# Choice of the matmul groups whose second and fourth Strassen-type products run as whole fp32 matmuls instead of split hi/lo passes

A Trainium2 kernel in Tile, reviewed for correctness before it was run.

## The reference

~~~python
import math
import jax, jax.numpy as jnp
from jax import lax
import numpy as np
D_MODEL = 1024
BATCH = 1
SEQ = 2048
DEPTH = 1
MEM_LEN = 256
ATT_WIDTH = D_MODEL // 2
HEAD_DIM = 64
N_ATT_HEADS = ATT_WIDTH // HEAD_DIM
CONV_WIDTH = D_MODEL - ATT_WIDTH
CONV_K = 3
DILATED_PATTERNS = ((128, 1), (512, 4), (2048, 16))
N_MEM_HEADS = 4
MEM_HEAD_DIM = D_MODEL // N_MEM_HEADS
D_FF = 4 * D_MODEL
NORM_EPS = 1e-6
NEG_INF = -1e30
IN_COLS = 3 * ATT_WIDTH + 3 * CONV_WIDTH
kernel_name = "hybrid_dilated_attn_shortconv_block"
def rms_norm(x, g):
    xf = x.astype(jnp.float32)
    y = xf * lax.rsqrt(jnp.mean(xf * xf, axis=-1, keepdims=True) + NORM_EPS)
    return (y * g.astype(jnp.float32)).astype(x.dtype)
def dilated_window_attention(q, k, v, window, dilation):
    b, s, h, e = q.shape
    steps = window // dilation
    span = steps * dilation
    s_pad = -(-s // span) * span
    nb = s_pad // span
    pad = ((0, 0), (0, s_pad - s), (0, 0), (0, 0))
    def blocks(t):
        return jnp.pad(t, pad).reshape(b, nb, steps, dilation, h, e)
    def with_prev(t):
        prev = jnp.pad(t, ((0, 0), (1, 0), (0, 0), (0, 0), (0, 0), (0, 0)))[:, :-1]
        return jnp.concatenate([prev, t], axis=2)
    qb = blocks(q)
    kk = with_prev(blocks(k))
    vv = with_prev(blocks(v))
    scale = 1.0 / math.sqrt(e)
    scores = jnp.einsum('bnqrhe,bnkrhe->bnrhqk', qb, kk).astype(jnp.float32) * scale
    i = jnp.arange(steps)[:, None]
    j = jnp.arange(2 * steps)[None, :]
    band = (j >= i) & (j <= i + steps)
    has_prev = (jnp.arange(nb) > 0)[:, None, None]
    valid = band[None] & (has_prev | (j[None] >= steps))
    scores = jnp.where(valid[None, :, None, None], scores, NEG_INF)
    lse = jax.nn.logsumexp(scores, axis=-1)
    p = jnp.exp(scores - lse[..., None]).astype(v.dtype)
    o = jnp.einsum('bnrhqk,bnkrhe->bnqrhe', p, vv)
    o = o.reshape(b, s_pad, h, e)[:, :s]
    lse = jnp.transpose(lse, (0, 1, 4, 2, 3)).reshape(b, s_pad, h)[:, :s]
    return o, lse
def short_gated_conv(bg, cg, xc, conv_w):
    u = cg * xc
    up = jnp.pad(u, ((0, 0), (CONV_K - 1, 0), (0, 0)))
    s = u.shape[1]
    conv = sum(up[:, tap:tap + s] * conv_w[tap] for tap in range(CONV_K))
    return bg * conv
def hybrid_mixer(h, w_in, conv_w, g_attn_out, g_conv_out, w_out):
    b, s, _ = h.shape
    proj = h @ w_in
    q, k, v, bg, cg, xc = jnp.split(proj, 6, axis=-1)
    q = q.reshape(b, s, N_ATT_HEADS, HEAD_DIM)
    k = k.reshape(b, s, N_ATT_HEADS, HEAD_DIM)
    v = v.reshape(b, s, N_ATT_HEADS, HEAD_DIM)
    outs, lses = [], []
    for window, dilation in DILATED_PATTERNS:
        o, lse = dilated_window_attention(q, k, v, window, dilation)
        outs.append(o)
        lses.append(lse)
    mix_w = jax.nn.softmax(jnp.stack(lses, axis=0), axis=0)
    attn = jnp.einsum('pbsh,pbshe->bshe', mix_w, jnp.stack(outs, axis=0).astype(jnp.float32))
    attn = attn.astype(h.dtype).reshape(b, s, ATT_WIDTH)
    conv = short_gated_conv(bg, cg, xc, conv_w)
    merged = jnp.concatenate([rms_norm(attn, g_attn_out), rms_norm(conv, g_conv_out)], axis=-1)
    return merged @ w_out
def memory_cross_attention(h, mem_n, w_q_mem, w_kv_mem, w_o_mem):
    b, s, _ = h.shape
    q = (h @ w_q_mem).reshape(b, s, N_MEM_HEADS, MEM_HEAD_DIM)
    kv = mem_n @ w_kv_mem
    k, v = jnp.split(kv, 2, axis=-1)
    k = k.reshape(b, MEM_LEN, N_MEM_HEADS, MEM_HEAD_DIM)
    v = v.reshape(b, MEM_LEN, N_MEM_HEADS, MEM_HEAD_DIM)
    scores = jnp.einsum('bshe,bmhe->bhsm', q, k).astype(jnp.float32) / math.sqrt(MEM_HEAD_DIM)
    p = jax.nn.softmax(scores, axis=-1).astype(v.dtype)
    o = jnp.einsum('bhsm,bmhe->bshe', p, v).reshape(b, s, D_MODEL)
    return o @ w_o_mem
def squared_relu_mlp(h, w_up, w_down):
    a = jax.nn.relu(h @ w_up)
    return (a * a) @ w_down
def setup_inputs(seed: int = 0) -> dict:
    key = jax.random.key(seed)
    ks = jax.random.split(key, 17)
    f32 = jnp.float32
    def dense(k, fan_in, shape, gain=1.0):
        return jax.random.normal(k, shape, f32) * (gain * fan_in ** -0.5)
    def gain(k, n):
        return 1.0 + 0.02 * jax.random.normal(k, (n,), f32)
    return {
        "x": jax.random.normal(ks[0], (BATCH, SEQ, D_MODEL), f32),
        "mem": jax.random.normal(ks[1], (BATCH, MEM_LEN, D_MODEL), f32),
        "g_mix": gain(ks[2], D_MODEL),
        "w_in": dense(ks[3], D_MODEL, (D_MODEL, IN_COLS)),
        "conv_w": dense(ks[4], CONV_K, (CONV_K, CONV_WIDTH)),
        "g_attn_out": gain(ks[5], ATT_WIDTH),
        "g_conv_out": gain(ks[6], CONV_WIDTH),
        "w_out": dense(ks[7], D_MODEL, (D_MODEL, D_MODEL), 0.5),
        "g_xattn": gain(ks[8], D_MODEL),
        "g_mem": gain(ks[9], D_MODEL),
        "w_q_mem": dense(ks[10], D_MODEL, (D_MODEL, D_MODEL)),
        "w_kv_mem": dense(ks[11], D_MODEL, (D_MODEL, 2 * D_MODEL)),
        "w_o_mem": dense(ks[12], D_MODEL, (D_MODEL, D_MODEL), 0.5),
        "g_mlp": gain(ks[13], D_MODEL),
        "w_up": dense(ks[14], D_MODEL, (D_MODEL, D_FF)),
        "w_down": dense(ks[15], D_FF, (D_FF, D_MODEL), 0.5),
        "g_final": gain(ks[16], D_MODEL),
    }
def reference(x, mem, g_mix, w_in, conv_w, g_attn_out, g_conv_out, w_out,
              g_xattn, g_mem, w_q_mem, w_kv_mem, w_o_mem,
              g_mlp, w_up, w_down, g_final):
    for _ in range(DEPTH):
        x = x + hybrid_mixer(rms_norm(x, g_mix), w_in, conv_w, g_attn_out, g_conv_out, w_out)
        x = x + memory_cross_attention(rms_norm(x, g_xattn), rms_norm(mem, g_mem),
                                       w_q_mem, w_kv_mem, w_o_mem)
        x = x + squared_relu_mlp(rms_norm(x, g_mlp), w_up, w_down)
    return rms_norm(x, g_final)
_drawn_inputs = setup_inputs
def setup_inputs(seed=0):
    import zlib
    import numpy as np
    out = dict(_drawn_inputs(seed))
    spreads = {}
    factors = {'g_mix': 3.424,
     'g_attn_out': 8.0,
     'g_conv_out': 8.0,
     'g_xattn': 8.0,
     'g_mem': 8.0,
     'g_mlp': 4.941,
     'g_final': 2.866}
    for name, (base, spread) in spreads.items():
        noise = np.random.default_rng([zlib.crc32(name.encode()), seed]).standard_normal(out[name].shape)
        drawn = base * np.exp(spread * noise) if base else spread * noise
        out[name] = __import__('jax').numpy.asarray(drawn.astype(out[name].dtype))
    for name, factor in factors.items():
        out[name] = (out[name] * factor).astype(out[name].dtype)
    return out
~~~

## The kernel before

This version passed the check below.

Parts that the change does not touch are left out, as marked.

~~~python
import concourse.bass as bass
from concourse import mybir
F32 = mybir.dt.float32
F32R = mybir.dt.float32r
AF = mybir.ActivationFunctionType
OP = mybir.AluOpType
AX = mybir.AxisListType
PSUM = bass.MemoryType.PSUM
T, D, FF, J = 2048, 1024, 4096, 256
KC = D // 128
NTB = T // 512
HT = 1024
EPS = 1e-6
NEG = -1e30
NPAGE, NW, NS = 20, 6, 10
def f(ap):
    return ap.bitcast(F32)
class Later:
    def __init__(self):
        self.t, self.n, self.todo = 0, 0, []
    def at(self, d, fn, *args):
        self.todo.append((self.t + d, self.n, fn, args))
        self.n += 1
    def tick(self):
        self.t += 1
        due = sorted(x for x in self.todo if x[0] <= self.t)
        self.todo = [x for x in self.todo if x[0] > self.t]
        for _, _, fn, args in due:
            fn(*args)
    def flush(self):
        while self.todo:
            self.tick()
def body(tc, a, out):
    with tc.manual_schedule():
        _body(tc, a, out)
def _body(tc, a, out):
    nc = tc.nc
    pe, dve, act, pool, sp = nc.tensor, nc.vector, nc.scalar, nc.gpsimd, nc.sync
    cp = tc.alloc_tile_pool(name="const", bufs=1)
    dp = tc.alloc_tile_pool(name="dram", bufs=1, space=bass.MemoryType.DRAM)
    mp = tc.alloc_tile_pool(name="main", bufs=1)
    pp = tc.alloc_tile_pool(name="psum", bufs=1, space=PSUM)
    lt = Later()
    later, tick = lt.at, lt.tick
    def page(shape, dt=F32):
        return mp.tile(shape, dt, name="pg", tag="pg", bufs=NPAGE)
    def w4(shape, dt=F32):
        return mp.tile(shape, dt, name="w4", tag="w4", bufs=NW)
    def s2(shape, dt=F32):
        return mp.tile(shape, dt, name="s2", tag="s2", bufs=NS)
    def bank(shape=(128, 512)):
        return pp.tile(list(shape), F32, name="ps", tag="ps", bufs=8)
    def const(name, shape):
        t = cp.tile(shape, F32, name=name)
        sp.dma_start(t, a[name])
        return t
    vd = dp.tile([3, T, 512], F32, name="vd")
    qkd = dp.tile([4, 4, 128, T], F32, name="qkd")
    bgd = dp.tile([NTB, 128, 4, 512], F32, name="bgd")
    ud = dp.tile([2, 128, 4, 512], F32, name="ud")
    cvd = dp.tile([4, 128, T], F32, name="cvd")
    atd = dp.tile([4, 128, T], F32, name="atd")
    x1d = dp.tile([KC, 128, T], F32, name="x1d")
    aqd = dp.tile([2, 2, 128, 4, 512], F32, name="aqd")
    wbd = dp.tile([2, 2, 128, 4, 512], F32, name="wbd")
    ptd = dp.tile([2, 2, 2, 128, 4, 512], F32, name="ptd")
    x2d = dp.tile([KC, 128, T], F32, name="x2d")
    memd = dp.tile([128, KC, J], F32, name="memd")
    mzd = dp.tile([4, 2, 3, 2, T], F32, name="mzd")
    btd = dp.tile([4, 3, 2, T], F32, name="btd")
    def split(hi, lo, src, eng=None):
        act.activation(hi, src, AF.Copy)
        (eng or dve).tensor_tensor(lo, src, f(hi), OP.subtract)
    def mm3(ps, items):
        n = len(items)
        for i, (wh, wl, xh, xl) in enumerate(items):
            pe.matmul(ps, wh, xh, start=i == 0, stop=False)
            pe.matmul(ps, wh, xl, start=False, stop=False)
            pe.matmul(ps, wl, xh, start=False, stop=i == n - 1)
    def rsqrt(dst, src, n, width):
        tmp = cp.tile([128, 32], F32, name="tmp", bufs=2)
        ms, s, r, t = (tmp[:, i * n:(i + 1) * n] for i in range(4))
        dve.tensor_scalar(ms, src, 1.0 / width, EPS, OP.mult, OP.add)
        act.activation(s, ms, AF.Sqrt)
        dve.reciprocal(r, s)
        dve.tensor_tensor(t, r, r, OP.mult)
        dve.tensor_tensor(t, t, ms, OP.mult)
        dve.tensor_scalar(t, t, -0.5, 1.5, OP.mult, OP.add)
        dve.tensor_tensor(dst, r, t, OP.mult)
    def rows(acc, to=None):
        n = acc.shape[1] // 128
        if to is None:
            to = cp.tile([128, 4], F32, name="rsum", bufs=3)[:, :n]
        tp = bank()[:, :n * 128]
        for j in range(n):
            pe.transpose(tp[:, j * 128:j * 128 + 128], acc[:, j * 128:j * 128 + 128], ident)
        dve.tensor_reduce(to, tp.rearrange("p (j c) -> p j c", c=128), op=OP.add, axis=AX.X)
        return to
    def rows_pe(acc):
        st = bank()
        n = acc.shape[1] // 128
        for j in range(n):
            pe.matmul(st[:, j:j + 1], acc[:, j * 128:j * 128 + 128], ones, start=True, stop=True)
        return st[:, :n]
    def bcast(r):
        rb = bank()
        n = r.shape[1]
        for j in range(n):
            pe.transpose(rb[:, j * 128:j * 128 + 128], r[:, j:j + 1].to_broadcast([128, 128]), ident)
        return rb[:, :n * 128]
    def rvec():
        return cp.tile([128, 8], F32, name="rvec", bufs=4)
    def addsq(acc, c, eng=None):
        if acc is None:
            acc = s2([128, c.shape[1]])
            act.activation(acc, c, AF.Square)
            return acc
        sq = s2([128, c.shape[1]])
        act.activation(sq, c, AF.Square)
        (eng or pool).tensor_tensor(acc, acc, sq, OP.add)
        return acc
    class Weights:
        def __init__(self, srcs, deep):
            self.srcs, self.deep, self.raw, self.hl = srcs, deep, {}, {}
        def load(self, i):
            if i >= len(self.srcs) or i in self.raw:
                return
            i -= i % 2
            t = page([128, 2, KC, 128])
            for j in range(2):
                self.raw[i + j] = t[:, j]
                sp.dma_start(t[:, j], self.srcs[i + j].rearrange("p (k c) -> p k c", k=KC))
        def split(self, i):
            if i < len(self.srcs) and i not in self.hl:
                self.load(i)
                self.hl[i] = w4([128, KC, 128], F32R), w4([128, KC, 128], F32R)
                for j, e in enumerate((dve if i else pool, pool)):
                    split(*(t_[:, 4 * j:4 * j + 4] for t_ in (*self.hl[i], self.raw[i])), e)
        def get(self, i):
            for d in range(2 + self.deep):
                self.split(i + d)
            for d in range(2, 7):
                self.load(i + d)
            return self.hl[i]
    order = (1, 2, 6, 7, 4, 5, 3)
    QUAD = [(0, 0), (0, 1), (1, 0), (1, 1)]
    DST = {1: (0, 0), 2: (0, 0), 6: (0, 1), 7: (1, 1), 4: (1, 0), 5: (1, 1), 3: (0, 1)}
    DONE = (2, 4, 5, 3)
    KIND = dict(enumerate(["vg", "ux", "qk"] * 2 + [None] * 2 + ["w", "w", "s", "s", "o", "o"] + ["up", "down"] * 8, -2))
    NS_ = len(KIND) - 2
    KEEP = {g: kd in ("ux", "qk", "up") or g == 1 for g, kd in KIND.items()}
    BQ = {g: {} for g in KIND}
    WQ, WP, OP_, S2_, TS, C = {}, {}, {}, {}, {}, {}
    LOOK = 4
    WHOLE = {(g, p) for g in range(-2, 12) if KIND[g] and (g in (-1,0)) for p in ((4, 5) if g == -2 else (2, 4))}
    bk, pss, OUT = {}, {}, {}
    WSUM = ({3: (-2, -1, 4, 5), 2: (-2, -1, 4, 5), 1: (14, 15, 16, 17), 4: (18, 19, 20, 21)},
            {3: (-2, -1, 2, 4), 2: (-2, 0, 3, 5), 1: (10, 13, 14, 17), 4: (18, 19, 20, 21)})
    OSUM = ({3: (0, 1, 2, 3), 2: (0, 1, 2, 3), 4: (6, 7, 8, 9), 1: (10, 11, 12, 13)},
            {3: (7, 7, 8, 8), 4: (11, 11, 12, 12), 1: (15, 15, 16, 16)})
    def w_load(g, i, j):
        WQ[g, i, j] = t_ = page([128, 4, 512])
        kd = KIND[g]
        if kd == "s":
            for m in range(4):
                t0 = g % 2 * HT + i * 512 + m * 128
                sp.dma_start(t_[:, m].rearrange("p (k c) -> p k c", k=4),
                             x1d[4 * j:4 * j + 4, :, t0:t0 + 128].rearrange("k p c -> p k c"))
        elif kd == "o":
            sp.dma_start(t_, wbd[i, j])
        else:
            src, r = {"vg": ("w_in", 0), "ux": ("w_in", 8), "qk": ("w_in", 16), "w": ("w_out", 0)}.get(kd, ("w_" + kd, (g - 12) // 2 % 4 * 8))
            if kd == "w":
                j = 1 - j
            sp.dma_start(t_, a[src][r + 4 * i:r + 4 * i + 4, :, j * 512:j * 512 + 512].rearrange("m p c -> p m c"))
    def w_src(g, p, m):
        return S2_[m] if p in (6, 3) else WQ[g, *{1: (0, 0), 2: (0, 1), 7: (0, 0), 4: (1, 1), 5: (1, 0)}[p]][:, m]
    def w_hi(n):
        g, r = divmod(n, 28)
        p, m = order[r // 4], r % 4
        if (g, p) in WHOLE:
            return
        src = w_src(g, p, m)
        if KIND[g] == "vg" and m > 1:
            WP[n] = t_ = page([128, 2, 4, 256], F32R) if m == 2 else WP[n - 1]
            hi, lo = (t_[:, l, :, m % 2 * 128:m % 2 * 128 + 128] for l in range(2))
            src = src.rearrange("p (k c) -> p k c", k=4)
        else:
            WP[n] = t_ = w4([128, 2, 4, 128], F32R)
            hi, lo = (t_[:, l].rearrange("p k c -> p (k c)") for l in range(2))
        act.activation(hi, src, AF.Copy)
        WP["lo", n] = lo, src, hi
    def w_lo(n, eng):
        if (n // 28, order[n % 28 // 4]) in WHOLE:
            return
        lo, src, hi = WP.pop(("lo", n))
        eng.tensor_tensor(lo, src, f(hi), OP.subtract)
    def w_sum(g, i, m):
        a11, a12, a21, a22 = (WQ[g, i_, j][:, m] for i_, j in QUAD)
        eng = pool if g == 6 and m > 1 else dve
        if i == 3:
            eng.tensor_tensor(a11, a11, a21, OP.subtract)
        if i == 2:
            S2_[m] = s2([128, 512])
            eng.tensor_tensor(S2_[m], a22, a11, OP.subtract)
        if i == 1:
            dve.tensor_tensor(a21, a21, a22, OP.add)
        if i == 4:
            dve.tensor_tensor(S2_[m], a12, S2_[m], OP.subtract)
    def o_sum(g, i, k):
        b11, b12, b21, b22 = (BQ[g][q][:, k] for q in QUAD)
        if g == -2:
            x, kx, y, op, to = {3: (b22, 4, b12, OP.subtract, b12), 2: (b11, 0, b12, OP.add, b11),
                                4: (b21, 4, b11, OP.subtract, b21), 1: (b22, 4, b11, OP.subtract, b11)}[i]
            dve.scalar_tensor_tensor(to, x, g_mix[:, kx + k:kx + k + 1], y, op0=OP.mult, op1=op)
            return
        if KEEP[g]:
            x, y, op = {3: (b12, b11, OP.subtract), 4: (b21, b12, OP.subtract), 1: (b22, b12, OP.subtract)}[i]
            to = TS[g, i, k] = s2([128, 512])
        else:
            x, y, op, to = {3: (b22, b12, OP.subtract, b12), 2: (b11, b12, OP.add, b11),
                            4: (b21, b11, OP.subtract, b21), 1: (b22, b11, OP.subtract, b11)}[i]
        dve.tensor_tensor(to, x, y, op)
    def o_src(g, p, k):
        if KEEP[g] and p in (7, 4, 5):
            return TS[g, {7: 3, 4: 4, 5: 1}[p], k]
        q = ({1: (0, 0), 2: (1, 0), 6: (0, 1), 3: (1, 1)} if KEEP[g] else
             {1: (0, 0), 2: (1, 0), 6: (0, 0), 7: (0, 1), 4: (1, 0), 5: (0, 0), 3: (1, 1)})[p]
        return BQ[g][q][:, k]
    def o_hi(o, k):
        g, r = divmod(o, 7)
        p = order[r]
        if (g, p) in WHOLE:
            return
        if k == 0:
            OP_[o] = [page([128, 4, 512], F32R) for l in range(2)]
        src = o_src(g, p, k)
        hi, lo = (OP_[o][l][:, k] for l in range(2))
        gk = {1: k, 2: 4 + k, 3: 4 + k}.get(p) if g == -2 else None
        if gk is None:
            act.activation(hi, src, AF.Copy)
        else:
            act.activation(hi, src, AF.Copy, scale=g_mix[:, gk:gk + 1])
        OP_["lo", o, k] = lo, src, hi, gk
    def o_lo(o, k, eng):
        if (o // 7, order[o % 7]) in WHOLE:
            return
        lo, src, hi, gk = OP_.pop(("lo", o, k))
        if gk is None:
            eng.tensor_tensor(lo, src, f(hi), OP.subtract)
        else:
            eng.scalar_tensor_tensor(lo, src, g_mix[:, gk:gk + 1], f(hi), op0=OP.mult, op1=OP.subtract)
    plan, post = {}, {}
    def put(n, *job):
        plan.setdefault(n, []).append(job)
    def after(n, *job):
        post.setdefault(n, []).append(job)
    def w_eng(n):
        g = n // 28
        if g == -2:
            return dve if n in (V0 + 13, V0 + 15, V0 + 17) else pool
        return dve if n % 4 == 1 and (KIND[g] in ("ux", "up", "down") and g != 19 or g == 10) else pool
    steps = [n for n in range(-56, NS_ * 28) if KIND[n // 28]]
    W0, V0 = 6 * 28, -56
    def w_at(n):
        if W0 <= n < W0 + 4:
            return W0 + (-2, -1, 0, 0)[n - W0], W0 + (-1, 0, 0, 1)[n - W0]
        if V0 + 8 <= n < V0 + 12:
            return (V0 + 7 + (n - V0 - 8) // 2,) * 2
        return n - LOOK, n - LOOK + 1
    def o_at(n, k):
        if n == V0:
            return n - 4, n - 4
        if n == V0 + 8:
            return (V0 + 6 + k // 2,) * 2
        return n - 4 + k // 2, n - 3 + k // 2
    for n in steps:
        put(w_at(n)[0], w_hi, n)
        if n % 4 == 0:
            for k in range(4):
                put(o_at(n, k)[0], o_hi, n // 4, k)
    put(V0 + 4, lambda: x_half())
    for n in steps:
        put(w_at(n)[1], w_lo, n, w_eng(n))
        if n % 4 == 0:
            for k in range(4):
                put(o_at(n, k)[1], o_lo, n // 4, k, dve)
    for g in KIND:
        if KIND[g]:
            for fn, tab in ((w_sum, WSUM[KEEP[g]]), (o_sum, OSUM[KEEP[g]])):
                for i, ds in tab.items():
                    for m, d in enumerate(ds):
                        if g == 6 and i in (2, 3):
                            d = (1, 2, 4, 5)[m] if fn is w_sum else (3, 3, 4, 4)[m]
                        if g == -2 and i in (2, 3):
                            d = (6 if fn is w_sum else 5) + m // 2
                        if g == -2 and fn is o_sum and i == 4:
                            d = 8 + m
                        put(28 * g + d, fn, g, i, m)
        if KIND[g] and g + 1 < NS_ and KIND[g + 1]:
            for d, q in ((13, (0, 0)), (19, (1, 1)), (21, (1, 0)), (22, (0, 1))):
                after(28 * g + d, w_load, g + 1, *q)
    def ahead(n):
        for fn, *args in plan.pop(n, ()):
            fn(*args)
    def behind(n):
        for fn, *args in post.pop(n, ()):
            fn(*args)
    def done(n):
        g, r = divmod(n, 28)
        OUT[KIND[g]](g, order[r // 4], r % 4, pss.pop(n))
    def step(n, prev=True):
        if prev:
            done(n - 1)
        ahead(n)
        pss[n] = mlp_mm(n)
        behind(n)
        tick()
    def mlp_mm(n, cols=slice(0, 512), mid=None):
        r = n % 28
        p, m = order[r // 4], r % 4
        if cols.start == 0:
            if p in (1, 2, 5):
                bk[p, m] = bank()
        ps = bk[{6: 1, 7: 1, 4: 1, 3: 5}.get(p, p), m][:, cols]
        if (n // 28, p) in WHOLE:
            return whole_mm(n, p, m, ps)
        wt, o = WP[n], OP_[n // 4]
        if KIND[n // 28] == "vg" and m > 1:
            for t in range(2):
                ts = slice((2 * m - 4 + t) * 128, (2 * m - 3 + t) * 128)
                for k in range(4):
                    for j, (l, x) in enumerate(((0, 0), (0, 1), (1, 0))):
                        pe.matmul(ps[:, t * 256:t * 256 + 256], o[x][:, k, ts], wt[:, l, k],
                                  start=t == k == j == 0 and p in (1, 2, 5), stop=k == 3 and j == 2, skip_group_check=True)
            return ps
        for k in range(4):
            for j, (l, x) in enumerate(((0, 0), (0, 1), (1, 0))):
                pe.matmul(ps, wt[:, l, k], o[x][:, k, cols], start=k == 0 and j == 0 and p in (1, 2, 5),
                          stop=k == 3 and j == 2, skip_group_check=True)
            if mid and k == 1:
                mid()
        return ps
    def whole_mm(n, p, m, ps):
        g = n // 28
        for t in range(2 if KIND[g] == "vg" and m > 1 else 1):
            for k in range(4):
                x, to = o_src(g, p, k), ps
                w = w_src(g, p, m)[:, k * 128:k * 128 + 128]
                if KIND[g] == "vg" and m > 1:
                    b = 2 * m - 4 + t
                    qi = {2: (0, 1), 4: (1, 1), 5: (1, 0)}[p]
                    w, x = x[:, b * 128:b * 128 + 128], WQ[g, *qi][:, 2:4, k * 128:k * 128 + 128]
                    to = ps[:, t * 256:t * 256 + 256].rearrange("p (j c) -> p j c", j=2)
                pe.matmul(to, w, x, start=t == k == 0 and p in (1, 2, 5), stop=k == 3, skip_group_check=True)
# ... lines 356 to 368 left out
    XH = [{}, {}]
# ... lines 370 to 376 left out
    g_mix = cp.tile([128, KC], F32, name="g_mix")
# ... lines 378 to 384 left out
    ones = cp.tile([128, 1], F32, name="ones")
    dve.memset(ones, 1.0)
    dummy = cp.tile([128, 1], F32, name="dummy")
# ... lines 388 to 406 left out
    r1 = cp.tile([128, 16], F32, name="r1")
    r1s = cp.tile([128, 16], F32, name="r1s")
    ss2 = cp.tile([128, 16], F32, name="ss2")
    rc = cp.tile([128, 16], F32, name="rc")
# ... lines 411 to 483 left out
    U, BG, CY = {}, {}, {}
# ... lines 485 to 602 left out
    K, QT, VT = {}, {}, {}
# ... lines 604 to 639 left out
    QO = (0, 2, 4, 6, 8, 9, 11, 13)
# ... lines 641 to 646 left out
    def qk(i):
        pr, pat, b = units[i]
        if pat == 2 and b == 0:
            stat[pr] = cp.tile([128, 2, 96], F32, name="stat", bufs=2)
# ... lines 651 to 661 left out
        S = bank()
        Sm = s2([128, 512])
        P = s2([128, 512])
# ... lines 665 to 721 left out
    def pv(i):
# ... lines 723 to 729 left out
        V = VT[pr, pat]
# ... lines 731 to 784 left out
    def comb_tb(pr, tb, eng, bts):
        ts = slice(tb * 512, tb * 512 + 512)
        N = [NT[pr, i] for i in range(3)]
# ... lines 788 to 854 left out
    A = {}
# ... lines 856 to 905 left out
    WS = Weights([a["w_kv"][i] for i in range(8, 16)] + [a["w_o"][i] for i in range(8)], True)
# ... lines 907 to 929 left out
    R = {}
# ... lines 931 to 953 left out
    PT = {}
# ... lines 955 to 957 left out
    def soft_out(g, p, m, ps):
# ... lines 959 to 961 left out
        P = C[g, i, j][:, m]
# ... lines 963 to 966 left out
        sm = cp.tile([128, 8], F32, name="small", bufs=6)
# ... lines 968 to 992 left out
    X, Y = [{}, {}], {}
    ssr = {}
    FIN = 14
# ... lines 996 to 1074 left out
    XLD = {(0, 0): 4, (1, 0): 6, (1, 1): 12, (0, 1): 13}
    XSC = {(0, 0): (9, 11, 13, 15), (1, 0): (20, 21, 22, 23), (1, 1): (21, 22, 23, 24), (0, 1): (27, 28, 29, 30)}
# ... lines 1077 to 1093 left out
    B = {}
# ... lines 1095 to 1239 left out
def kernel(**inputs):
# ... lines 1241 to 1246 left out
    aps = {n: nc.dram_tensor(n, v.shape, mybir.dt.from_np(v.dtype), kind="ExternalInput").ap()
           for n, v in arrays.items()}
    out = nc.dram_tensor("out_0_dram", (KC, 128, T), F32, kind="ExternalOutput").ap()
# ... lines 1250 to 1257 left out
~~~

## The change

The kernel computes each projection group as seven block products, normally with both operands split into float32r hi and lo parts and three passes. For groups in `WHOLE`, products 2 and 4 skip the split and feed the unsplit fp32 blocks straight to the tensor engine. This saves ScalarE, VectorE and GpSimd work as well as `w4` and page slots. The change moves that treatment from the first `ux` and `qk` groups (-1 and 0) to the two `w_out` groups (6 and 7).

~~~diff
--- before.py
+++ after.py
@@ -151,9 +151,9 @@
     KEEP = {g: kd in ("ux", "qk", "up") or g == 1 for g, kd in KIND.items()}
     BQ = {g: {} for g in KIND}
     WQ, WP, OP_, S2_, TS, C = {}, {}, {}, {}, {}, {}
     LOOK = 4
-    WHOLE = {(g, p) for g in range(-2, 12) if KIND[g] and (g in (-1,0)) for p in ((4, 5) if g == -2 else (2, 4))}
+    WHOLE = {(g, p) for g in range(-2, 12) if KIND[g] and (g in (6,7)) for p in ((4, 5) if g == -2 else (2, 4))}
     bk, pss, OUT = {}, {}, {}
     WSUM = ({3: (-2, -1, 4, 5), 2: (-2, -1, 4, 5), 1: (14, 15, 16, 17), 4: (18, 19, 20, 21)},
             {3: (-2, -1, 2, 4), 2: (-2, 0, 3, 5), 1: (10, 13, 14, 17), 4: (18, 19, 20, 21)})
     OSUM = ({3: (0, 1, 2, 3), 2: (0, 1, 2, 3), 4: (6, 7, 8, 9), 1: (10, 11, 12, 13)},
~~~

## The check

The check is the build for the chip, then a run in the instruction-level simulator with its race detector on. The run must end, and the outputs must be finite and agree with the reference within bounds. The ways it can end:

A. it passes
B. a data race: two accesses to the same memory (SBUF, PSUM or DRAM) that nothing orders, a PSUM bank conflict among them
C. a semaphore race: a wait that different increments can meet, or an increment or clear that is not ordered with a wait and can change what the wait sees
D. deadlock or hang: instructions wait on each other for ever, whether the build finds the cycle, the simulator stops, or the run times out
E. NaN or inf turns up in an output or on the way
F. wrong values: finite, but they differ from the reference by more than the check allows
G. a read of memory that was never written or still holds another tile's data, or an access out of bounds
H. the build refuses the kernel: no space, an operand or instruction that the hardware rules do not allow, or a check of the builder such as low-precision accumulation
I. the chip stops the program with an error

## The review, before the run

`KIND` starts at -2, so groups -1 and 0 are `ux` and `qk`, and groups 6 and 7 are both `w`. `KEEP` is true for -1 and 0 and false for 6 and 7. The change therefore moves `WHOLE` from groups that preserve their activation blocks to groups that overwrite them in place.

**When operands are read.** In the split path, `o_hi` and `o_lo` read the source blocks at steps n-4 to n-2 and leave private copies in `OP_`. For product 2 (`order[1]`, r = 4..7) `o_at` gives r = 0,0,1,1 for hi and r = 1,1,2,2 for lo. `whole_mm` makes no copy. Each of the four steps calls `o_src(g, p, k)` and reads `BQ` directly, so the block must stay unchanged through r = 7.

**Product 2, activations (least trust).** For non-`KEEP` groups `o_src` maps product 2 to `BQ[g][(1, 0)]`, which is b21. `o_sum` with i = 4 is `(b21, b11, OP.subtract, b21)`, an in-place write. `OSUM[0]` schedules it with `4: (6, 7, 8, 9)`. The overrides for g == 6 touch only i in (2, 3), and g = 7 has none.

`step` runs `ahead(n)` before `mlp_mm(n)`. The trip through product 2 is then:
- r = 4 and 5 (m = 0, 1): b21 is intact and the product is correct.
- r = 6 (m = 2): chunk k = 0 already holds b21 - b11, where b11 has become b11 + b22 - b12.
- r = 7 (m = 3): chunks k = 0 and k = 1 are already replaced.

In groups -1 and 0 the same i = 4 sum goes to a fresh `TS[g, i, k] = s2(...)`, which is why the old choice was safe.

**Size of the error.** The gains are near 8, so the extra term has a standard deviation of about 8·√3 ≈ 14 per element. `w_out` has a standard deviation of about 0.5/32 = 0.0156. One wrong 128-long chunk adds about √128·14·0.0156 ≈ 2.5, and two add about 3.5. The true mixer output has a standard deviation near 4 and x near 1. One output quadrant gets wrong values in half its feature blocks, in both token halves. This is far beyond rounding and finite, and it flows into `x1d` and every later stage.

**Race or not.** In code order the VectorE write comes after the PE reads of r = 5 and before those of r = 6. The same tile is named on both sides, so the framework orders them. The matmul reads a defined, written value, so neither a race nor an uninitialised read is expected.

**Product 4, activations.** b21 is final after r = 9, product 4 reads it at r = 16..19, and nothing writes it later. Safe.

**Weights.** Product 2 reads a12 and product 4 reads a22. `w_sum` writes only a11, a21 and `S2_`. The next group's a22 page is loaded by `after(28 * g + 19, ...)`, behind the last product-4 matmul, and its a12 page after r = 22; each is a new `page` tile, not a write into this group's. Safe.

**PSUM.** Product 2 opens its own bank with `start` at k = 0. Product 4 accumulates into product 1's bank with start False, as it did before in groups -1 and 0. Safe.

**Slots.** Groups 6 and 7 drop two `OP_` pages for each whole product and hold b21 about five steps longer, so the net is no worse. Groups -1 and 0 regain the split, as groups 2 and 3 already run it. At most two `OP_` pairs are live (4 pages), a level the old code already reached at products 5 and 3. `w4` needs about five live tiles of six. Their `TS` tiles for i = 4 are released earlier. No new cycle is visible, though the hidden parts also use pages.

**Shapes.** `whole_mm` ignores `cols` and `mid`. A hidden half-width call inside groups 6 or 7 would break the build, but nothing shown suggests one.

**Numerics elsewhere.** Split passes in -1 and 0 match groups 2 and 3, which passed.

Chances: A 2%, B 2%, C 1%, D 4%, E 1%, F 85%, G 2%, H 3%, I 0%.

Forecast: F.

## The result

The version gave wrong values.

~~~text
output 0 (1, 2048, 1024): relative error 5.275e-01 (under 2e-2 is asked for); farthest at (0, 379, 434): -10.389359474182129 for 3.0780861377716064
~~~

## Why

The changed line makes `WHOLE` equal to products 2 and 4 of groups 6 and 7. `KIND` starts at -2, so these are the two `w` groups. `KEEP` holds only for `ux`, `qk`, `up` and group 1, so it is false for both.

In the split path the activation block is copied early. For product 2 (r = 4 to 7), `return n - 4 + k // 2, n - 3 + k // 2` puts `o_hi` at r = 0, 0, 1, 1 and `o_lo` at r = 1, 1, 2, 2. The matmuls then read `OP_`. For a pair in `WHOLE` both functions return at once, and `whole_mm` calls `x, to = o_src(g, p, k), ps` at every step. The live block must therefore stay unchanged through r = 7.

For a group that is not kept, `o_src` maps product 2 to `BQ[g][(1, 0)]`, which is b21. `o_sum` overwrites that block with `4: (b21, b11, OP.subtract, b21)`. `OSUM[0]` schedules it with `4: (6, 7, 8, 9)`, and no override moves i = 4 for groups 6 and 7. `step` runs `ahead(n)` before `mlp_mm(n)`, so:

- r = 4 and 5 (m = 0, 1): b21 is intact.
- r = 6 (m = 2): chunk 0 is already b21 minus the running b11, which by then is b11 + b22 - b12.
- r = 7 (m = 3): chunks 0 and 1 are replaced.

Product 2 goes to `DST` (0, 0). Feature blocks 2 and 3 of that quadrant are wrong in each group. The message is compatible with this, though later stages also mix features: token 379 lies in the first 512, and feature 434 lies in block 434 // 128 = 3. This assumes that the host layout and the output code, both left out, number blocks in order. The error then passes through the later stages, which agrees with 5.275e-01 overall.

Nothing is unordered here. The VectorE write stands in code order between PE reads of the same tile, and every value read was written. This agrees with a failure by values, with no race and no unwritten read.

In groups -1 and 0 the same sum goes to `to = TS[g, i, k] = s2([128, 512])`, so b21 survives. That is why the earlier choice passed.

No repair is shown. Going back to `(g in (-1,0))` is the version that passed. One small repair that keeps the new choice is to widen the existing override to

`if g in (-2, 6, 7) and fn is o_sum and i == 4:`

with its `d = 8 + m` (not run). The first write then comes at `ahead` of r = 8, after the last product-2 matmul. It still precedes the i = 1 overwrite of b11, chunk by chunk: 8 to 11 against 10 to 13. Product 4 first reads the block at r = 16. This cures the order of events; it does not merely quiet the check.

Product 4 needs no change, because b21 is final after r = 9 (after r = 11 with the repair) and product 4 first reads it at r = 16. The weights need none either: `w_sum` writes a11, a21 and `S2_`, never a12 or a22.

The evidence does not settle whether the repaired version would meet the 2e-2 bound, since the code that fills `BQ` and consumes the outputs is left out. Nor does it split the 5.275e-01 into direct error and later spread.

## On a chip

Yes, a chip should be expected to compute wrong sums in the same way, with nothing shown that would raise an error, because the overwrite is placed, in order, before the matmuls that still need the old block. This rests on the kernel's code and the simulator's wrong values; no chip run is shown.

## The review in hindsight

The review was right in both cause and letter. The deciding step was to ask how long an operand must live once the copy is gone: "`whole_mm` makes no copy", so "the block must stay unchanged through r = 7". It then set that against `4: (6, 7, 8, 9)` and the order of `ahead(n)` and `mlp_mm(n)` inside `step`.

It also explained why the old groups passed, by following `KEEP` to the fresh `TS` tile. It treated the write and the reads as ordered, which led to wrong values and not a race.

The reported worst element lies in block m = 3 of the quadrant that product 2 feeds, provided blocks are numbered in order. That is where the review expected two replaced chunks. Its size estimate assumed normalised inputs with gains near 8. The lines that fill `BQ` are left out, so the figure stays rough, but the forecast did not hang on it.

## What to carry to other kernels

When a change drops a private copy and reads the source directly, the source's last read moves later. Compare every in-place write of that source with the new last read, step by step, including which of the two runs first within a step. Do this again for each group the option is moved to, because a group that writes its sums to fresh tiles may tolerate what an in-place group does not. A correctly ordered overwrite can show up as nothing but wrong values, so a silent race detector does not clear it.
